# Expert up-projection weights of the MoE loop loaded in two column halves, each with its own semaphores and its own release point

A Trainium2 kernel in raw Bass, reviewed for correctness before it was run.

## The reference

~~~python
import math
import jax
import jax.numpy as jnp
from jax import lax
import numpy as np
D_MODEL = 1024
BATCH = 1
SEQ = 256
DEPTH = 1
DEC_BATCH = 1
DEC_SEQ = 32
PAST_LEN = 256
CHUNK = 64
HEAD_DIM = 64
ATTN_SCALE = HEAD_DIM ** -0.5
A_HEADS = 4
A_WIDTH = A_HEADS * HEAD_DIM
A_PREV_CHUNKS = 8
A_REACH = A_PREV_CHUNKS * CHUNK
A_REL_CLIP = 128
B_HEADS = 8
B_KV_HEADS = 2
B_GROUP = B_HEADS // B_KV_HEADS
B_WIDTH = B_HEADS * HEAD_DIM
B_KV_WIDTH = B_KV_HEADS * HEAD_DIM
B_WINDOW = 128
B_PREV_CHUNKS = B_WINDOW // CHUNK
T5_BUCKETS = 32
T5_MAX_DISTANCE = 128
C_CH = D_MODEL // 4
CONV_W = 31
MIX_WIDTH = A_WIDTH + B_WIDTH + C_CH
IN_PROJ_WIDTH = 3 * A_WIDTH + B_WIDTH + 2 * B_KV_WIDTH + 2 * C_CH
SPLIT_POINTS = (A_WIDTH, 2 * A_WIDTH, 3 * A_WIDTH, 3 * A_WIDTH + B_WIDTH,
                3 * A_WIDTH + B_WIDTH + B_KV_WIDTH, 3 * A_WIDTH + B_WIDTH + 2 * B_KV_WIDTH)
N_EXPERTS = 32
TOP_K = 4
D_FF = D_MODEL
SWIGLU_LIMIT = 7.0
SWIGLU_ALPHA = 1.702
EXPERT_BLOCK = 128
DEEPNORM_ALPHA = (2 * DEPTH) ** 0.25
DEEPNORM_BETA = (8 * DEPTH) ** -0.25
LN_EPS = 1e-5
NEG_INF = -1e30
kernel_name = 'hybrid_streaming_encoder_step'
def layer_norm(x, g, b):
    xf = x.astype(jnp.float32)
    mu = jnp.mean(xf, axis=-1, keepdims=True)
    var = jnp.mean(jnp.square(xf - mu), axis=-1, keepdims=True)
    y = (xf - mu) * lax.rsqrt(var + LN_EPS) * g.astype(jnp.float32) + b.astype(jnp.float32)
    return y.astype(x.dtype)
def chunk_band(x, n_prev):
    b, t = x.shape[:2]
    nc = t // CHUNK
    xc = x.reshape(b, nc, CHUNK, *x.shape[2:])
    xp = jnp.concatenate([jnp.zeros((b, n_prev, CHUNK) + x.shape[2:], x.dtype), xc], axis=1)
    idx = np.arange(nc)[:, None] + np.arange(n_prev + 1)[None, :]
    return xp[:, idx].reshape(b, nc, (n_prev + 1) * CHUNK, *x.shape[2:])
def band_valid(nc, n_prev):
    return (np.arange(nc)[:, None] - n_prev + np.arange((n_prev + 1) * CHUNK)[None, :] // CHUNK) >= 0
def band_rel(n_prev):
    return np.arange((n_prev + 1) * CHUNK)[None, :] - n_prev * CHUNK - np.arange(CHUNK)[:, None]
def cache_rel(n_cache, s):
    return np.concatenate([np.arange(n_cache) - n_cache, np.arange(s)])[None, :] - np.arange(s)[:, None]
def clipped_rel_bias(rel, table):
    idx = np.clip(rel, -A_REL_CLIP, A_REL_CLIP) + A_REL_CLIP
    return jnp.moveaxis(table[idx].astype(jnp.float32), -1, 0)
def t5_bucket(rel):
    nb = T5_BUCKETS // 2
    max_exact = nb // 2
    n = np.abs(rel)
    nf = np.maximum(n, 1).astype(np.float32)
    large = max_exact + (np.log(nf / max_exact) / math.log(T5_MAX_DISTANCE / max_exact)
                         * (nb - max_exact)).astype(np.int32)
    large = np.minimum(large, nb - 1)
    return np.where(rel > 0, nb, 0) + np.where(n < max_exact, n, large)
def t5_rel_bias(rel, table):
    return jnp.moveaxis(table[t5_bucket(rel)].astype(jnp.float32), -1, 0)
def sink_softmax(logits, sink):
    m = jnp.maximum(jnp.max(logits, axis=-1, keepdims=True), sink)
    e = jnp.exp(logits - m)
    return e / (jnp.sum(e, axis=-1, keepdims=True) + jnp.exp(sink - m))
def glu(g):
    a, gate = jnp.split(g, 2, axis=-1)
    return a * jax.nn.sigmoid(gate)
def project_heads(h, w_in):
    b, t = h.shape[:2]
    qa, ka, va, qb, kb, vb, g = jnp.split(h @ w_in, list(SPLIT_POINTS), axis=-1)
    heads = lambda a, n: a.reshape(b, t, n, HEAD_DIM)
    return (heads(qa, A_HEADS), heads(ka, A_HEADS), heads(va, A_HEADS),
            heads(qb, B_HEADS), heads(kb, B_KV_HEADS), heads(vb, B_KV_HEADS), glu(g))
def band_attention_a_prompt(q, k, v, table):
    b, t = q.shape[:2]
    nc = t // CHUNK
    qc = q.reshape(b, nc, CHUNK, A_HEADS, HEAD_DIM)
    kb, vb = chunk_band(k, A_PREV_CHUNKS), chunk_band(v, A_PREV_CHUNKS)
    logits = jnp.einsum('bcqhd,bckhd->bhcqk', qc, kb).astype(jnp.float32) * ATTN_SCALE
    logits = logits + clipped_rel_bias(band_rel(A_PREV_CHUNKS), table)[None, :, None]
    logits = jnp.where(band_valid(nc, A_PREV_CHUNKS)[None, None, :, None, :], logits, NEG_INF)
    p = jax.nn.softmax(logits, axis=-1).astype(v.dtype)
    return jnp.einsum('bhcqk,bckhd->bcqhd', p, vb).reshape(b, t, A_WIDTH)
def band_attention_a_sample(q, k_all, v_all, n_cache, table):
    b, s = q.shape[:2]
    logits = jnp.einsum('bqhd,bkhd->bhqk', q, k_all).astype(jnp.float32) * ATTN_SCALE
    logits = logits + clipped_rel_bias(cache_rel(n_cache, s), table)[None]
    p = jax.nn.softmax(logits, axis=-1).astype(v_all.dtype)
    return jnp.einsum('bhqk,bkhd->bqhd', p, v_all).reshape(b, s, A_WIDTH)
def window_attention_b_prompt(q, k, v, table, sinks):
    b, t = q.shape[:2]
    nc = t // CHUNK
    qc = q.reshape(b, nc, CHUNK, B_KV_HEADS, B_GROUP, HEAD_DIM)
    kb, vb = chunk_band(k, B_PREV_CHUNKS), chunk_band(v, B_PREV_CHUNKS)
    logits = jnp.einsum('bcqngd,bcknd->bngcqk', qc, kb).astype(jnp.float32) * ATTN_SCALE
    bias = t5_rel_bias(band_rel(B_PREV_CHUNKS), table).reshape(B_KV_HEADS, B_GROUP, CHUNK, -1)
    logits = logits + bias[None, :, :, None]
    logits = jnp.where(band_valid(nc, B_PREV_CHUNKS)[None, None, None, :, None, :], logits, NEG_INF)
    sink = sinks.astype(jnp.float32).reshape(B_KV_HEADS, B_GROUP)[None, :, :, None, None, None]
    p = sink_softmax(logits, sink).astype(v.dtype)
    return jnp.einsum('bngcqk,bcknd->bcqngd', p, vb).reshape(b, t, B_WIDTH)
def window_attention_b_sample(q, k_all, v_all, n_cache, table, sinks):
    b, s = q.shape[:2]
    qg = q.reshape(b, s, B_KV_HEADS, B_GROUP, HEAD_DIM)
    logits = jnp.einsum('bqngd,bknd->bngqk', qg, k_all).astype(jnp.float32) * ATTN_SCALE
    bias = t5_rel_bias(cache_rel(n_cache, s), table).reshape(B_KV_HEADS, B_GROUP, s, -1)
    logits = logits + bias[None]
    sink = sinks.astype(jnp.float32).reshape(B_KV_HEADS, B_GROUP)[None, :, :, None, None]
    p = sink_softmax(logits, sink).astype(v_all.dtype)
    return jnp.einsum('bngqk,bknd->bqngd', p, v_all).reshape(b, s, B_WIDTH)
def conv_module_tail(u_ext, conv_w, conv_b, ln_g, ln_b):
    y = lax.conv_general_dilated(u_ext, conv_w[:, None, :].astype(u_ext.dtype), window_strides=(1,),
                                 padding='VALID', dimension_numbers=('NWC', 'WIO', 'NWC'),
                                 feature_group_count=C_CH)
    return jax.nn.silu(layer_norm(y + conv_b, ln_g, ln_b))
def mixer_prompt(h, w_in, w_out, rel_a, t5_table, sinks, conv_w, conv_b, cln_g, cln_b):
    b, t = h.shape[:2]
    qa, ka, va, qb, kb, vb, u = project_heads(h, w_in)
    oa = band_attention_a_prompt(qa, ka, va, rel_a)
    ob = window_attention_b_prompt(qb, kb, vb, t5_table, sinks)
    u_ext = jnp.concatenate([jnp.zeros((b, CONV_W - 1, C_CH), u.dtype), u], axis=1)
    oc = conv_module_tail(u_ext, conv_w, conv_b, cln_g, cln_b)
    out = jnp.concatenate([oa, ob, oc], axis=-1) @ w_out
    na, nb = min(A_REACH, t), min(B_WINDOW, t)
    state = (ka[:, t - na:], va[:, t - na:], kb[:, t - nb:], vb[:, t - nb:], u_ext[:, -(CONV_W - 1):])
    return out, state
def mixer_sample(h, ca_k, ca_v, cb_k, cb_v, conv_state,
                 w_in, w_out, rel_a, t5_table, sinks, conv_w, conv_b, cln_g, cln_b):
    qa, ka, va, qb, kb, vb, u = project_heads(h, w_in)
    na, nb = ca_k.shape[1], cb_k.shape[1]
    ka_all = jnp.concatenate([ca_k, ka], axis=1)
    va_all = jnp.concatenate([ca_v, va], axis=1)
    kb_all = jnp.concatenate([cb_k, kb], axis=1)
    vb_all = jnp.concatenate([cb_v, vb], axis=1)
    oa = band_attention_a_sample(qa, ka_all, va_all, na, rel_a)
    ob = window_attention_b_sample(qb, kb_all, vb_all, nb, t5_table, sinks)
    u_ext = jnp.concatenate([conv_state, u], axis=1)
    oc = conv_module_tail(u_ext, conv_w, conv_b, cln_g, cln_b)
    out = jnp.concatenate([oa, ob, oc], axis=-1) @ w_out
    state = (ka_all[:, -na:], va_all[:, -na:], kb_all[:, -nb:], vb_all[:, -nb:], u_ext[:, -(CONV_W - 1):])
    return out, state
def moe_ffn(h, w_router, b_router, w_e_in, b_e_in, w_e_out, b_e_out):
    b, t, d = h.shape
    n_tok = b * t
    n_assign = n_tok * TOP_K
    tok = h.reshape(n_tok, d)
    logits = (tok @ w_router).astype(jnp.float32) + b_router.astype(jnp.float32)
    top_val, top_idx = lax.top_k(logits, TOP_K)
    gate = jax.nn.softmax(top_val, axis=-1)
    flat_e = top_idx.reshape(n_assign)
    order = jnp.argsort(flat_e)
    sorted_e = flat_e[order]
    counts = jnp.bincount(flat_e, length=N_EXPERTS)
    padded = (counts + EXPERT_BLOCK - 1) // EXPERT_BLOCK * EXPERT_BLOCK
    pad_end = jnp.cumsum(padded)
    pad_start = pad_end - padded
    grp_start = jnp.cumsum(counts) - counts
    slot_sorted = pad_start[sorted_e] + jnp.arange(n_assign) - grp_start[sorted_e]
    slot = jnp.zeros((n_assign,), jnp.int32).at[order].set(slot_sorted.astype(jnp.int32))
    n_blocks = -(-n_assign // EXPERT_BLOCK) + N_EXPERTS
    rows = jnp.zeros((n_blocks * EXPERT_BLOCK, d), tok.dtype).at[slot].set(jnp.repeat(tok, TOP_K, axis=0))
    block_e = jnp.minimum(jnp.searchsorted(pad_end, jnp.arange(n_blocks) * EXPERT_BLOCK, side='right'),
                          N_EXPERTS - 1)
    def expert_block(args):
        xb, e = args
        hid = xb @ w_e_in[e] + b_e_in[e]
        x_glu, x_lin = jnp.split(hid, 2, axis=-1)
        x_glu = jnp.minimum(x_glu, SWIGLU_LIMIT)
        x_lin = jnp.clip(x_lin, -SWIGLU_LIMIT, SWIGLU_LIMIT)
        act = x_glu * jax.nn.sigmoid(SWIGLU_ALPHA * x_glu) * (x_lin + 1.0)
        return act @ w_e_out[e] + b_e_out[e]
    out_rows = lax.map(expert_block, (rows.reshape(n_blocks, EXPERT_BLOCK, d), block_e))
    picked = out_rows.reshape(n_blocks * EXPERT_BLOCK, d)[slot].reshape(n_tok, TOP_K, d)
    y = jnp.einsum('nk,nkd->nd', gate.astype(picked.dtype), picked)
    return y.reshape(b, t, d)
def trunk_layer(x, c, mixer, w_ada, b_ada, ln_g, ln_b, w_router, b_router, w_e_in, b_e_in, w_e_out, b_e_out):
    mod = jax.nn.silu(c) @ w_ada + b_ada
    sh1, sc1, g1, sh2, sc2, g2 = jnp.split(mod[:, None, :], 6, axis=-1)
    mix, state = mixer(x * (1.0 + sc1) + sh1)
    x = layer_norm(DEEPNORM_ALPHA * x + g1 * mix, ln_g[0], ln_b[0])
    ffn = moe_ffn(x * (1.0 + sc2) + sh2, w_router, b_router, w_e_in, b_e_in, w_e_out, b_e_out)
    x = layer_norm(DEEPNORM_ALPHA * x + g2 * ffn, ln_g[1], ln_b[1])
    return x, state
def setup_inputs(seed: int = 0) -> dict:
    key = jax.random.key(seed)
    ks = jax.random.split(key, 32)
    f32 = jnp.float32
    def normal(k, shape, scale):
        return jax.random.normal(k, shape, f32) * scale
    a_cache = min(A_REACH, PAST_LEN)
    b_cache = min(B_WINDOW, PAST_LEN)
    return {
        'x_prompt': normal(ks[0], (BATCH, SEQ, D_MODEL), 1.0),
        'x_sample': normal(ks[1], (DEC_BATCH, DEC_SEQ, D_MODEL), 1.0),
        'cache_a_k': normal(ks[2], (DEPTH, DEC_BATCH, a_cache, A_HEADS, HEAD_DIM), 1.0),
        'cache_a_v': normal(ks[3], (DEPTH, DEC_BATCH, a_cache, A_HEADS, HEAD_DIM), 1.0),
        'cache_b_k': normal(ks[4], (DEPTH, DEC_BATCH, b_cache, B_KV_HEADS, HEAD_DIM), 1.0),
        'cache_b_v': normal(ks[5], (DEPTH, DEC_BATCH, b_cache, B_KV_HEADS, HEAD_DIM), 1.0),
        'state_conv': normal(ks[6], (DEPTH, DEC_BATCH, CONV_W - 1, C_CH), 0.5),
        'c_prompt': normal(ks[7], (BATCH, D_MODEL), 1.0),
        'c_sample': normal(ks[8], (DEC_BATCH, D_MODEL), 1.0),
        'w_in': normal(ks[9], (DEPTH, D_MODEL, IN_PROJ_WIDTH), D_MODEL ** -0.5),
        'w_out': normal(ks[10], (DEPTH, MIX_WIDTH, D_MODEL), MIX_WIDTH ** -0.5 * DEEPNORM_BETA),
        'rel_bias_a': normal(ks[11], (DEPTH, 2 * A_REL_CLIP + 1, A_HEADS), 0.1),
        't5_bias': normal(ks[12], (T5_BUCKETS, B_HEADS), 0.1),
        'sinks': normal(ks[13], (DEPTH, B_HEADS), 0.5),
        'conv_w': normal(ks[14], (DEPTH, CONV_W, C_CH), CONV_W ** -0.5),
        'conv_b': normal(ks[15], (DEPTH, C_CH), 0.02),
        'conv_ln_g': 1.0 + normal(ks[16], (DEPTH, C_CH), 0.05),
        'conv_ln_b': normal(ks[17], (DEPTH, C_CH), 0.02),
        'w_ada': normal(ks[18], (DEPTH, D_MODEL, 6 * D_MODEL), 0.5 * D_MODEL ** -0.5),
        'b_ada': normal(ks[19], (DEPTH, 6 * D_MODEL), 0.02),
        'ln_g': 1.0 + normal(ks[20], (DEPTH, 2, D_MODEL), 0.05),
        'ln_b': normal(ks[21], (DEPTH, 2, D_MODEL), 0.02),
        'w_router': normal(ks[22], (DEPTH, D_MODEL, N_EXPERTS), D_MODEL ** -0.5),
        'b_router': normal(ks[23], (DEPTH, N_EXPERTS), 0.01),
        'w_e_in': normal(ks[24], (DEPTH, N_EXPERTS, D_MODEL, 2 * D_FF), D_MODEL ** -0.5),
        'b_e_in': normal(ks[25], (DEPTH, N_EXPERTS, 2 * D_FF), 0.02),
        'w_e_out': normal(ks[26], (DEPTH, N_EXPERTS, D_FF, D_MODEL), D_FF ** -0.5 * DEEPNORM_BETA),
        'b_e_out': normal(ks[27], (DEPTH, N_EXPERTS, D_MODEL), 0.02),
    }
def reference(x_prompt, x_sample, cache_a_k, cache_a_v, cache_b_k, cache_b_v, state_conv,
              c_prompt, c_sample, w_in, w_out, rel_bias_a, t5_bias, sinks, conv_w, conv_b,
              conv_ln_g, conv_ln_b, w_ada, b_ada, ln_g, ln_b, w_router, b_router,
              w_e_in, b_e_in, w_e_out, b_e_out):
    xp, xs = x_prompt, x_sample
    states_p, states_s = [], []
    for l in range(DEPTH):
        mix_w = (w_in[l], w_out[l], rel_bias_a[l], t5_bias, sinks[l],
                 conv_w[l], conv_b[l], conv_ln_g[l], conv_ln_b[l])
        ffn_w = (w_ada[l], b_ada[l], ln_g[l], ln_b[l], w_router[l], b_router[l],
                 w_e_in[l], b_e_in[l], w_e_out[l], b_e_out[l])
        xp, sp = trunk_layer(xp, c_prompt, lambda h: mixer_prompt(h, *mix_w), *ffn_w)
        xs, ss = trunk_layer(
            xs, c_sample,
            lambda h: mixer_sample(h, cache_a_k[l], cache_a_v[l], cache_b_k[l], cache_b_v[l],
                                   state_conv[l], *mix_w),
            *ffn_w)
        states_p.append(sp)
        states_s.append(ss)
    a_k_p, a_v_p, b_k_p, b_v_p, conv_p = (jnp.stack(z) for z in zip(*states_p))
    a_k_s, a_v_s, b_k_s, b_v_s, conv_s = (jnp.stack(z) for z in zip(*states_s))
    return (xp, xs, a_k_p, a_v_p, b_k_p, b_v_p, conv_p, a_k_s, a_v_s, b_k_s, b_v_s, conv_s)
_drawn_inputs = setup_inputs
def setup_inputs(seed=0):
    import zlib
    import numpy as np
    out = dict(_drawn_inputs(seed))
    spreads = {}
    factors = {'rel_bias_a': 47.662,
     't5_bias': 38.113,
     'sinks': 64.0,
     'conv_b': 8.0,
     'conv_ln_g': 8.0,
     'conv_ln_b': 48.296,
     'b_router': 32.351,
     'b_e_in': 29.338,
     'b_e_out': 21.685}
    for name, (base, spread) in spreads.items():
        noise = np.random.default_rng([zlib.crc32(name.encode()), seed]).standard_normal(out[name].shape)
        drawn = base * np.exp(spread * noise) if base else spread * noise
        out[name] = jnp.asarray(drawn.astype(out[name].dtype))
    for name, factor in factors.items():
        out[name] = (out[name] * factor).astype(out[name].dtype)
    return out
~~~

## The kernel before

This version passed the check below.

Parts that the change does not touch are left out, as marked.

~~~python
import math
from contextlib import ExitStack
import numpy as np
import concourse.bass as bass
from concourse import mybir
F32 = mybir.dt.float32
BF16 = mybir.dt.bfloat16
I32 = mybir.dt.int32
ALU = mybir.AluOpType
ACT = mybir.ActivationFunctionType
AX_X = mybir.AxisListType.X
P = 128
D = 1024
DK = D // P
SEQ, DEC, PAST = 256, 32, 256
NTOK = SEQ + DEC
TS = [128, 128, 32]
T0 = [0, 128, 256]
GROUP = [0, 0, 1]
CHUNK = 64
HD = 64
SCALE = HD ** -0.5
AH, BH = 4, 8
A_CLIP = 128
BCACHE = 128
SA_K, SB_K = PAST + DEC, BCACHE + DEC
T5_BUCKETS, T5_MAX = 32, 128
C_CH = 256
CONV_W = 31
PADW = CONV_W - 1
U_S = PADW + SEQ
U_LEN = U_S + PADW + DEC
Y_LEN = U_LEN - PADW
NE, TOPK = 32, 4
SLOTS = 64
LIMIT = 7.0
SW_ALPHA = 1.702
ALPHA = 2 ** 0.25
EPS = 1e-5
NEG = -1e30
EXT = 512
# ... lines 42 to 53 left out
def hybrid_streaming_encoder_step(nc, x_prompt, x_sample, cache_a_k, cache_a_v, cache_b_k, cache_b_v, state_conv,
# ... lines 55 to 60 left out
    with ExitStack() as ctx:
        def sb(name, shape, dt=F32):
            return ctx.enter_context(nc.sbuf_tensor(name, shape, dt))
        def sem(name):
            return ctx.enter_context(nc.semaphore(name))
        W1 = [sb("w1_even", [P, DK * 2 * D]), sb("w1_odd", [P, DK * 2 * D])]
        W2 = sb("w2", [P, DK * D])
        w1v = [w[:, :].rearrange("p (k n) -> p k n", k=DK) for w in W1]
        w2v = W2[:, :].rearrange("p (k n) -> p k n", k=DK)
        XY = sb("xy", [P, 3, D])
        HB = sb("hb", [P, 3584])
        B3 = sb("b3", [96, 3 * D], BF16)
        MT = sb("mt", [P, 4096])
# ... lines 74 to 112 left out
        be_res = W2[0:32, 6324:7348]
        be_mid = W2[0:32, 7348:7860].bitcast(BF16)
        x1_fin = W1[0][:, 0:3072].rearrange("p (t d) -> p t d", t=3)
        g2b = W1[0][:, 3072:5120].rearrange("p (g d) -> p g d", g=2)
        lng2 = W1[0][:, 5120:6144]
        lnb2 = W1[0][:, 6144:7168]
        ident = sb("ident", [P, P])
        anti = sb("anti", [P, P])
        anti32 = sb("anti32", [P, P])
        upper = sb("upper", [P, P], BF16)
        ones = sb("ones", [P, P], BF16)
        eye3 = sb("eye3", [96, NE], BF16)
        iota = sb("iota", [P, 5 * 2 * SLOTS])
        cT = sb("cT", [P, 2, DK])
        scT = sb("scT", [P, DK, 2])
        csig = sb("csig", [P, 2, DK])
        modc = sb("modc", [P, 2, 2, DK])
        tabA = sb("tabA", [AH, 2 * A_CLIP + 1])
        tabB = sb("tabB", [BH, T5_BUCKETS])
        cwT = sb("cwT", [P, 2, 32])
        cbc = sb("cbc", [P, 2])
        nsink = sb("nsink", [P, BH])
        nsink_s = sb("nsink_s", [P, 2])
        stat = sb("stat", [P, 2, 2])
        dsink = sb("dsink", [P, 2, 2])
        esum = sb("esum", [P, 2, 2])
        esink = sb("esink", [P, 2, 2])
        rinv = sb("rinv", [P, 2])
        mx = sb("mx", [P, 2])
        bnst = sb("bnst", [P, 2, 6])
        bnmv = sb("bnmv", [P, 2])
        rstd = sb("rstd", [P, 1])
        wr = sb("wr", [P, DK, NE])
        brb = sb("brb", [P, NE])
        lg = sb("lg", [P, 3, NE])
        top8 = sb("top8", [P, 8])
        rt = sb("rt", [P, 4, NE])
        rs = sb("rs", [P, 4])
        maskb = sb("maskb", [P, 3, NE], BF16)
        maskf = sb("maskf", [P, 3, NE])
        gate = sb("gate", [P, 3, NE])
        rank = sb("rank", [P, 3, NE])
        cnt = sb("cnt", [1, 4, NE])
        cumf = sb("cumf", [1, NE + 3])
        cum = sb("cum", [1, NE + 3], I32)
        rkc = sb("rkc", [P, 3, 1])
        gtc = sb("gtc", [P, 3, 1])
        cstat = sb("cstat", [P, 3, 2])
        cstd = sb("cstd", [P, 3])
        sel = sb("sel", [96, 2, SLOTS], BF16)
        pick = sb("pick", [P, 3, SLOTS], BF16)
        gpick = sb("gpick", [P, 3, 2 * SLOTS])
        gpickT = sb("gpickT", [P, NTOK])
        bank = [ctx.enter_context(nc.psum_tensor(f"bank{j}", [P, 512], F32)) for j in range(8)]
        ld = {n: sem(f"ld_{n}") for n in (
            "c", "x", "cs", "ka", "kb", "v", "tabs", "cb", "cln", "sinks", "be", "wr", "ext", "toep", "wout",
            "brow", "final", "x1s")}
        ld_win = [sem(f"ld_win{j}") for j in range(4)]
        ld_ada = [sem("ld_ada0"), sem("ld_ada1")]
        ld_bada = [sem("ld_bada0"), sem("ld_bada1")]
        ld_w1 = [sem("ld_w1_even"), sem("ld_w1_odd")]
        ld_w2 = sem("ld_w2")
        st_mod = [sem("st_mod0"), sem("st_mod1")]
        st_out = sem("st_out")
        pool_chain, dve_chain, act_chain = sem("pool_chain"), sem("dve_chain"), sem("act_chain")
        consts_done, b3_done, ext_done, masks_done, cs_zero = (
            sem(n) for n in ("consts_done", "b3_done", "ext_done", "masks_done", "cs_zero"))
        csig_done, scT_done = sem("csig_done"), sem("scT_done")
        ada_done, mod_ready = sem("ada_done"), sem("mod_ready")
        tr_done, tr_used = sem("tr_done"), sem("tr_used")
        h1_ready = sem("h1_ready")
        proj_done, proj_used, gate_sig, u_ready = (sem(n) for n in ("proj_done", "proj_used", "gate_sig", "u_ready"))
        qk_copied = sem("qk_copied")
        conv_done, conv_var, conv_std, conv_z, conv_sig, conv_out = (
            sem(n) for n in ("conv_done", "conv_var", "conv_std", "conv_z", "conv_sig", "conv_out"))
        u_gated = sem("u_gated")
        kt_ready, ust_ready, ust_sent = sem("kt_ready"), sem("ust_ready"), sem("ust_sent")
        keys_ready = sem("keys_ready")
        log_done, negm_done, exp_done, prob_done = (sem(n) for n in ("log_done", "negm_done", "exp_done", "prob_done"))
        pT_done, pT_copied, o_done, o_copied = (sem(n) for n in ("pT_done", "pT_copied", "o_done", "o_copied"))
        op_done, op_used, ln_var, ln_std, x1_ready, h2_ready = (
            sem(n) for n in ("op_done", "op_used", "ln_var", "ln_std", "x1_ready", "h2_ready"))
        part1, part2, part3, res1, res2 = (sem(n) for n in ("part1", "part2", "part3", "res1", "res2"))
        h2T_done, h2T_copied, lg_done, mask_done, rank_done, cum_ready = (
            sem(n) for n in ("h2T_done", "h2T_copied", "lg_done", "mask_done", "rank_done", "cum_ready"))
        y_zero, moe_zero = sem("y_zero"), sem("moe_zero")
        m = {n: sem(f"m_{n}") for n in (
            "cur", "pick", "gath_a", "gath_b", "xT_a", "xT_b", "G", "glu", "sig", "gs", "c01", "y01", "L", "lin_a", "lin",
            "act_a", "act", "c2", "y2", "gT", "gT_copied", "T_a", "T_b", "aT_a", "aT_b", "S2", "out")}
        sel_ready, cur_ready, top_done, gexp_done = (sem(n) for n in ("sel_ready", "cur_ready", "top_done", "gexp_done"))
        fin_c, fin_y, fin_var, fin_std, fin_ready = (
            sem(n) for n in ("fin_c", "fin_y", "fin_var", "fin_std", "fin_ready"))
        block = ctx.enter_context(nc.Block())
        ATT = [("A", t, j) for t in range(2) for j in range(2)] + [("B", t, i) for t in range(2) for i in range(4)] \
            + [("SA", 2, 0), ("SB", 2, 0), ("SB", 2, 1)]
        NATT = len(ATT)
        PROJ = ["gg0", "ga0", "gg1", "ga1", "k0", "k1", "q0", "q1", "qb0", "qb1", "qb2", "qb3", "kb"]
        PIECE = {"g": 0, "k": 1, "q": 1, "qb": 2, "kb": 3}
        QK_AT = {"q0": 0, "q1": 1, "k0": 2, "k1": 3, "qb0": 4, "qb1": 5, "qb2": 6, "qb3": 7, "kb": 8}
        NPROJ = len(PROJ) + 3
        W_K, W_VA, W_QB, W_KB, W_VB, W_G = 256, 512, 768, 1280, 1408, 1536
        J_CS, J_KA, J_KB = 0, 1, 2
        J_M = 3
        J_H = 4
        J_Y = J_H + 6
        J_KT = J_Y + 2
        J_U = J_KT + 3
        J_Z = J_U + 1
        J_H2 = J_Z + 2
        N_OUT = 4 + 4 + 4 + 3
        def block_range(eng, i, p):
            lo = eng.value_load(cum[0:1, bass.ds(2 * i + p + 2, 1)], min_val=0, max_val=160)
            hi = eng.value_load(cum[0:1, bass.ds(2 * i + p + 3, 1)], min_val=1, max_val=160)
            return lo, hi
        def exps_through(s):
            return sum((1 if t == 2 else 2) + (kind in ("B", "SB")) for kind, t, _ in ATT[:s + 1])
        def probs_through(s):
            return sum(1 if t == 2 else 2 for _, t, _ in ATT[:s + 1])
        def logit_bank(s, h):
            return bank[(4, 2)[h] + s % 2]
        def keys_of(kind, t):
            return {"SA": SA_K, "SB": SB_K}.get(kind, P * (t + 1))
        @block.sync
        def _(sp):
            def ada_unit(u):
                pair, half = divmod(u, 2)
                if u >= 2:
                    sp.wait_ge(ada_done, u - 1)
                sp.dma_start(ring[:, u % 2], w_ada[0, 512 * half:512 * (half + 1), D * pair:D * (pair + 1)]
                             .rearrange("(k p) n -> p k n", p=P)).then_inc(ld_ada[u % 2], 16)
                if half == 0:
                    if pair >= 2:
                        sp.wait_ge(mod_ready, pair - 1)
                    for j in range(2):
                        src = b_ada[0:1, D * pair + 512 * j:D * pair + 512 * (j + 1)].to_broadcast([2, 512])
                        sp.dma_start(bada[32 * j:32 * j + 2, pair % 2, :], src).then_inc(ld_bada[pair % 2], 16)
            for u in range(4):
                ada_unit(u)
            wi = w_in[0].rearrange("(k p) n -> p k n", p=P)
            win = w1v[0]
            for piece, cols in ((0, [(W_G, 2048)]), (1, [(0, 512)]), (2, [(W_QB, W_KB)]), (3, [(W_VA, W_QB), (W_KB, W_G)])):
                for a, b in cols:
                    if piece == 2:
                        for h in range(BH):
                            to = a + HD * (2 * (h % 4) + h // 4)
                            sp.dma_start(win[:, :, to:to + HD], wi[:, :, a + HD * h:a + HD * (h + 1)]).then_inc(ld_win[piece], 16)
                    else:
                        sp.dma_start(win[:, :, a:b], wi[:, :, a:b]).then_inc(ld_win[piece], 16)
            for u in range(4, 12):
                ada_unit(u)
            sp.wait_ge(ust_sent, 32)
            sp.wait_ge(conv_z, 1)
            sp.wait_ge(b3_done, 1)
            wo = w_out[0]
            for j in (0, 1):
                sp.dma_start(w2v[:, j, :], wo[P * j:P * (j + 1), :]).then_inc(ld["wout"], 16)
            for hf in range(2):
                sp.dma_start(w2v[64 * hf:64 * hf + 64, 2:6, :], wo[256 + 256 * hf:512 + 256 * hf, :]
                             .rearrange("(i p) n -> p i n", p=64)).then_inc(ld["wout"], 16)
            for j in (6, 7):
                sp.dma_start(w2v[:, j, :], wo[P * j:P * (j + 1), :]).then_inc(ld["wout"], 16)
            sp.wait_ge(ada_done, 12)
            sp.wait_ge(st_mod[0], 2 * 32)
            sp.wait_ge(st_mod[1], 2 * 32)
            for dst, at in ((g1b, 2), (sh2b, 3), (sc2b, 4)):
                sp.dma_start(dst[:, 0, :], mod_dram[0:1, D * at:D * (at + 1)].to_broadcast([P, D])).then_inc(ld["brow"], 16)
                sp.dma_start(dst[0:32, 1, :], mod_dram[1:2, D * at:D * (at + 1)].to_broadcast([32, D])).then_inc(ld["brow"], 16)
            sp.dma_start(lng, ln_g[0, 0:1, :].to_broadcast([P, D])).then_inc(ld["brow"], 16)
            sp.dma_start(lnb, ln_b[0, 0:1, :].to_broadcast([P, D])).then_inc(ld["brow"], 16)
            def load_w1(par, e):
                src = w_e_in[0, e] if isinstance(e, int) else w_e_in[0, bass.ds(e, 1)].rearrange("a d n -> (a d) n")
                src = src.rearrange("(k p) n -> p k n", p=P)
                for j in range(4):
                    sp.dma_start(w1v[par][:, 2 * j:2 * j + 2, :], src[:, 2 * j:2 * j + 2, :]).then_inc(ld_w1[par], 16)
            def load_w2(e):
                src = w_e_out[0, e] if isinstance(e, int) else w_e_out[0, bass.ds(e, 1)].rearrange("a d n -> (a d) n")
                src = src.rearrange("(k p) n -> p k n", p=P)
                for j in range(2):
                    sp.dma_start(w2v[:, 4 * j:4 * j + 4, :], src[:, 4 * j:4 * j + 4, :]).then_inc(ld_w2, 16)
            sp.wait_ge(proj_done, NPROJ)
            load_w1(0, 0)
            sp.wait_ge(op_done, 3)
            load_w2(0)
            sp.wait_ge(h2_ready, 3)
            sp.wait_ge(part3, 3)
            sp.wait_ge(st_out, 16 * (N_OUT - 3))
            load_w1(1, 1)
            sp.wait_ge(cum_ready, 1)
            def freed(e):
                return sp.snap(sp.value_load(cum[0:1, bass.ds(e + 3, 1)], min_val=1, max_val=160) + 1,
                               min_val=2, max_val=161)
            with sp.Fori(0, NE // 2 - 1) as i:
                v = freed(2 * i)
                w = freed(2 * i + 1)
                sp.wait_ge(m["L"], v)
                load_w1(0, 2 * i + 2)
                sp.wait_ge(m["S2"], v)
                load_w2(2 * i + 1)
                sp.wait_ge(m["L"], w)
                load_w1(1, 2 * i + 3)
                sp.wait_ge(m["S2"], w)
                load_w2(2 * i + 2)
            v = sp.snap(sp.value_load(cum[0:1, NE + 1:NE + 2], min_val=1, max_val=160) + 1, min_val=2, max_val=161)
            sp.wait_ge(m["S2"], v)
            load_w2(NE - 1)
            for t in range(3):
                sp.dma_start(x1_fin[0:TS[t], t, :], x1_dram[T0[t]:T0[t] + TS[t], :]).then_inc(ld["final"], 16)
            sp.dma_start(g2b[:, 0, :], mod_dram[0:1, 5 * D:6 * D].to_broadcast([P, D])).then_inc(ld["final"], 16)
            sp.dma_start(g2b[0:32, 1, :], mod_dram[1:2, 5 * D:6 * D].to_broadcast([32, D])).then_inc(ld["final"], 16)
            sp.dma_start(lng2, ln_g[0, 1:2, :].to_broadcast([P, D])).then_inc(ld["final"], 16)
            sp.dma_start(lnb2, ln_b[0, 1:2, :].to_broadcast([P, D])).then_inc(ld["final"], 16)
            for t in range(3):
                sp.wait_ge(fin_ready, t + 1)
                dst = y_prompt[0, T0[t]:T0[t] + P, :] if t < 2 else y_sample[0]
                sp.dma_start(dst, x1_fin[0:TS[t], t, :]).then_inc(st_out, 16)
            sp.wait_ge(st_out, 16 * N_OUT)
        @block.gpsimd
        def _(pool):
            count = [0]
            def link(ins):
                count[0] += 1
                ins.then_inc(pool_chain, 1)
                pool.wait_ge(pool_chain, count[0])
            g = nc.gpsimd
            g.memset(cs, 0.0).then_inc(cs_zero, 1)
            for tile in (ident, anti, anti32):
                link(g.memset(tile[:, :], 0.0))
            link(g.memset(upper[:, :], 1.0))
            link(g.memset(eye3[:, :], 0.0))
            g.memset(ones[:, :], 1.0).then_inc(consts_done, 1)
            link(g.affine_select(out=ident[:, :], in_=ident[:, :], compare_op=ALU.not_equal, fill=1.0, base=0,
                                 pattern=[[-1, P]], channel_multiplier=1))
            link(g.affine_select(out=anti[:, :], in_=anti[:, :], compare_op=ALU.not_equal, fill=1.0, base=-(P - 1),
                                 pattern=[[1, P]], channel_multiplier=1))
            a32 = anti32[:, :].rearrange("p (b j) -> p b j", b=4)
            link(g.affine_select(out=a32, in_=a32, compare_op=ALU.not_equal, fill=1.0, base=-31,
                                 pattern=[[-32, 4], [1, 32]], channel_multiplier=1))
            link(g.affine_select(out=upper[:, :], in_=upper[:, :], compare_op=ALU.is_ge, fill=0.0, base=-1,
                                 pattern=[[1, P]], channel_multiplier=-1))
            for j in range(3):
                link(g.affine_select(out=eye3[:, :], in_=eye3[:, :], compare_op=ALU.not_equal, fill=1.0, base=-32 * j,
                                     pattern=[[-1, NE]], channel_multiplier=1))
            g.iota(iota[:, :], pattern=[[SLOTS, 5], [0, 2], [1, SLOTS]], base=0, channel_multiplier=0,
                   allow_small_or_imprecise_dtypes=True).then_inc(consts_done, 1)
            extA = MT[0:AH, 0:EXT]
            extB = MT[0:BH, EXT:2 * EXT]
            pool.wait_ge(ld["tabs"], 32)
            g.tensor_copy(extA[:, 0:256], tabA[:, 0:1].to_broadcast([AH, 256])).then_inc(ext_done, 1)
            g.tensor_copy(extA[:, 256:512], tabA[:, 0:256]).then_inc(ext_done, 1)
            for a, b, bk in t5_runs():
                g.tensor_copy(extB[:, a:b], tabB[:, bk:bk + 1].to_broadcast([BH, b - a])).then_inc(ext_done, 1)
            g.memset(uext[:, :, 0:PADW], 0.0).then_inc(masks_done, 1)
            pool.wait_ge(ld["be"], 32)
            for j in range(3):
                c = slice(D * j, D * (j + 1))
                link(g.tensor_copy(B3[0:32, c], be_src[:, c]))
                link(g.tensor_tensor(be_res, be_src[:, c], B3[0:32, c], ALU.subtract))
                link(g.tensor_copy(be_mid, be_res))
                link(g.tensor_copy(B3[32:64, c], be_mid))
                link(g.tensor_tensor(be_res, be_res, be_mid, ALU.subtract))
# ... lines 373 to 391 left out
        def _(eng):
# ... lines 393 to 422 left out
            eng.dma_start(brb[:, :], b_router[0:1, :].to_broadcast([P, NE])).then_inc(ld["wr"], 16)
            for src, dst, n in ((cache_a_k, o_ak_s, PAST), (cache_a_v, o_av_s, PAST), (cache_b_k, o_bk_s, BCACHE), (cache_b_v, o_bv_s, BCACHE)):
                eng.dma_start(dst[0, 0, 0:n - DEC].rearrange("p h d -> p (h d)"), src[0, 0, DEC:n].rearrange("p h d -> p (h d)"))\
                   .then_inc(st_out, 16)
            eng.wait_ge(ld["c"], 32)
# ... lines 428 to 465 left out
            for t in range(3):
                a.activation(zsig[0:TS[t], t, :], zrow[0:TS[t], t, :], ACT.Sigmoid).then_inc(conv_sig, 1)
            def dma_out(dst, src):
                eng.dma_start(dst, src).then_inc(st_out, 16)
            dma_out(o_av_p[0, 0].rearrange("(t p) h d -> p t (h d)", p=P), vtok[:, 0:2, 0:256])
            dma_out(o_bv_p[0, 0].rearrange("p h d -> p (h d)"), vtok[:, 1, 256:384])
# ... lines 472 to 547 left out
            def moe(p, lo, hi):
                with eng.Fori(lo, hi) as n:
                    n1 = eng.snap(n + 1)
                    n2 = eng.snap(n + 2)
                    eng.wait_ge(m["gath_a"], n2)
                    eng.wait_ge(m["L"], n1)
# ... lines 554 to 576 left out
        def _(dve):
# ... lines 578 to 602 left out
            def add_mod(pair):
# ... lines 604 to 610 left out
                for j in range(2):
                    r = slice(32 * j, 32 * j + 2)
                    ins = v.scalar_tensor_tensor(out=modr[r, pair % 2, :], in0=bank[pair % 2][r, :], scalar=one,
                                                 in1=bada[r, pair % 2, :], op0=ALU.add, op1=ALU.add)
# ... lines 615 to 731 left out
            def copy_o(s):
# ... lines 733 to 738 left out
                else:
                    r = slice(64 * j, 64 * j + 64)
                    ins = v.tensor_copy(hT[r, 2:6, SEQ:NTOK], bank[7][r, 0:P].rearrange("p (i q) -> p i q", i=4))
                ins.then_inc(o_copied, 1)
# ... lines 743 to 779 left out
            for t in range(3):
                n = TS[t]
                dve.wait_ge(lg_done, t + 1)
                L = lg[0:n, t, :]
# ... lines 784 to 829 left out
            def moe(p, e, lo, hi):
                free = dve.snap(dve.value_load(cum[0:1, bass.ds(e + 1, 1)], min_val=0, max_val=160) + 1,
                                min_val=1, max_val=161)
                picked = dve.snap(lo + 1)
                e1 = dve.snap(e + 1)
                dve.wait_ge(m["S2"], free)
                v.tensor_scalar(sel[:, p, :], eye3[:, bass.ds(e, 1)].to_broadcast([96, SLOTS]), 1.0, None, ALU.mult)\
# ... lines 837 to 839 left out
                v.tensor_scalar(gtc[:, :, :], gate[:, :, bass.ds(e, 1)], 1.0, None, ALU.mult).then_inc(cur_ready, 1)
                e2 = dve.snap(2 * e1)
                with dve.Fori(lo, hi) as n:
                    n1 = dve.snap(n + 1)
                    n2 = dve.snap(n + 2)
                    at = nc.s_assert_within(dve.snap((n - lo) * (2 * SLOTS)), 0, 4 * 2 * SLOTS, skip_runtime_bounds_check_because="an expert has at most five blocks")
                    dve.wait_ge(cur_ready, e2)
                    dve.wait_ge(m["gath_b"], n1)
# ... lines 848 to 878 left out
            with dve.Fori(0, NE // 2) as i:
                for p in range(2):
                    moe(p, dve.snap(2 * i + p, min_val=0, max_val=NE - 1), *block_range(dve, i, p))
            total = dve.snap(dve.value_load(cum[0:1, NE + 2:NE + 3], min_val=32, max_val=160) + 1, min_val=33, max_val=161)
            dve.wait_ge(m["y01"], total)
            dve.wait_ge(m["y2"], total)
# ... lines 885 to 897 left out
        def _(pe):
# ... lines 899 to 918 left out
            def ada(u):
                pair, half = divmod(u, 2)
                pe.wait_ge(ld_ada[u % 2], 16 * (u // 2 + 1))
                if half == 0 and pair >= 2:
                    pe.wait_ge(mod_ready, pair - 1)
                for q in range(4):
                    k = 4 * half + q
                    for j in range(2):
                        ins = mm(bank[pair % 2][32 * j:32 * j + 2, :], scT[:, k, :], ring[:, u % 2, q, 512 * j:512 * (j + 1)],
# ... lines 928 to 940 left out
            for t in range(3):
                for j in range(2):
# ... lines 943 to 946 left out
                    ins.then_inc(tr_done, 1)
            win = w1v[0]
            pe.wait_ge(tr_used, J_H + 6)
            for n, name in enumerate(PROJ + ["v0", "v1", "v2"]):
# ... lines 951 to 1008 left out
            def logits(s):
# ... lines 1010 to 1014 left out
                if t < 2:
                    for h in range(2):
# ... lines 1017 to 1019 left out
                        mm(out, anti[:, :], bias, start=True, stop=False)
                        r = slice(64 * h, 64 * h + 64)
                        q, k = (j, 2 + j) if kind == "A" else (4 + j, 8)
                        ins = mm(out, qkT[r, q, P * t:P * (t + 1)], qkT[r, k, 0:nk], start=False, stop=True)
                else:
                    mm(ps[:, 0:nk], anti32[:, :], bias_sa if kind == "SA" else bias_sb[:, j, :], start=True, stop=False,
                       skip_group_check=True)
                    for h in range(4):
                        if kind == "SA":
                            r = slice(64 * (h % 2), 64 * (h % 2) + 64)
                            q, keys = qkT[r, h // 2, SEQ:NTOK], kT_s[r, h // 2, :]
                        else:
                            r = slice(64 * j, 64 * j + 64)
                            q, keys = qkT[r, 4 + h, SEQ:NTOK], kbT_s[r, :]
                        ins = mm(ps[32 * h:32 * h + 32, 0:nk], q, keys, start=False, stop=True, skip_group_check=True)
# ... lines 1035 to 1083 left out
            logits(0)
            for s in range(NATT):
                if s + 1 < NATT:
                    logits(s + 1)
                if s < 8:
                    ada(4 + s)
                transpose_p(s)
                values(s)
            pe.wait_ge(ld["wout"], 6 * 16)
            pe.wait_ge(o_copied, NATT)
            pe.wait_ge(tr_used, J_Z + 2)
            pe.wait_ge(mod_ready, 6)
            for t in range(2):
                for j in range(2):
                    for k in range(DK):
                        ins = mm(bank[4 + 2 * t + j][:, :], hT[:, k, P * t:P * (t + 1)], w2v[:, k, 512 * j:512 * (j + 1)],
                                 start=(k == 0), stop=(k == DK - 1))
                ins.then_inc(op_done, 1)
            for k in range(DK):
                for j in range(2):
                    ins = mm(bank[0][32 * j:32 * j + 32, :], hT[:, k, SEQ:NTOK], w2v[:, k, 512 * j:512 * (j + 1)],
                             start=(k == 0), stop=(k == DK - 1))
            ins.then_inc(op_done, 1)
            pe.wait_ge(ld["wr"], 32)
            for t in range(3):
                n = TS[t]
                pe.wait_ge(h2_ready, t + 1)
                for j in range(2):
                    if t >= 1:
                        pe.wait_ge(h2T_copied, 2 * t + j - 1)
                    for q in range(4):
                        k = 4 * j + q
                        ins = nc.tensor.transpose(bank[2 + j][:, P * q:P * q + n], h2rows[t][0:n, P * k:P * (k + 1)], ident[0:n, 0:n])
                    ins.then_inc(h2T_done, 1)
                pe.wait_ge(h2T_copied, 2 * t + 2)
                for k in range(DK):
                    ins = mm(bank[(1, 6, 7)[t]][0:n, 0:NE], hT[:, k, T0[t]:T0[t] + n], wr[:, k, :], start=(k == 0), stop=(k == DK - 1))
                ins.then_inc(lg_done, 1)
            pe.wait_ge(mask_done, 3)
            for t in range(3):
                n = TS[t]
                out = bank[1][0:n, 128 + NE * t:128 + NE * (t + 1)]
                for b in range(t):
                    mm(out, ones[:, 0:n], maskb[:, b, :], start=(b == 0), stop=False)
                mm(out, upper[0:n, 0:n], maskb[0:n, t, :], start=(t == 0), stop=True)
            for t in range(3):
                ins = mm(bank[1][0:1, 256:256 + NE], ones[0:TS[t], 0:1], maskb[0:TS[t], t, :], start=(t == 0), stop=(t == 2))
            ins.then_inc(rank_done, 1)
            pe.wait_ge(cum_ready, 1)
            pe.wait_ge(b3_done, 1)
            for name in ("gath_a", "gath_b", "G", "c01", "L", "c2", "gT", "T_a", "T_b", "S2"):
                pe.sem_inc(m[name], 1)
            tiles = ((0, (3, 4)), (1, (5, 0)), (2, (6, 7)))
            def combine(t, banks):
                for h in range(2):
                    ins = mm(bank[banks[h]][0:TS[t], :], gpickT[64 * h:64 * h + 64, T0[t]:T0[t] + TS[t]], outb[64 * h:64 * h + 64, :],
                             start=True, stop=True)
                return ins
            def moe(p, i, lo, hi):
                e1 = pe.snap(2 * i + (p + 1))
                w1 = pe.snap(64 * i + 64)
                w2 = pe.snap(64 * i + 32 * (p + 1))
                w1t, w2t = w1v[p], w2v
                with pe.Fori(lo, hi) as n:
                    n1 = pe.snap(n + 1)
                    n2 = pe.snap(n + 2)
                    pe.wait_ge(m["y01"], n1)
                    pe.wait_ge(m["pick"], n2)
                    for k in range(DK):
                        if k == 4:
                            pe.wait_ge(m["lin"], n1)
                        out = bank[0 if k < 4 else 2][:, SLOTS * (k % 4):SLOTS * (k % 4 + 1)]
                        for t in range(2):
                            for j in range(3):
                                mm(out, hb[:, t, j, P * k:P * (k + 1)], pick[:, t, :], start=(t == 0 and j == 0), stop=False)
                        ins = mm(out, hb_s[0:96, P * k:P * (k + 1)], pick[0:96, 2, :], start=False, stop=True)
                        if k == 3:
                            ins.then_inc(m["gath_a"], 1)
                    ins.then_inc(m["gath_b"], 1)
                    def up(bk, first, done):
                        for h in range(2):
                            mm(bank[bk][64 * h:64 * h + 64, :], sel[:, p, :], B3[:, first + 512 * h:first + 512 * (h + 1)],
                               start=True, stop=False)
                        for k in range(DK):
                            if bk == 1 and k == 0:
                                pe.wait_ge(m["xT_a"], n2)
                                pe.wait_ge(ld_w1[p], w1)
                            if bk == 1 and k == 4:
                                pe.wait_ge(m["xT_b"], n2)
                            for h in range(2):
                                ins = mm(bank[bk][64 * h:64 * h + 64, :], xT[:, SLOTS * k:SLOTS * (k + 1)],
                                         w1t[:, k, first + 512 * h:first + 512 * (h + 1)], start=False, stop=(k == DK - 1))
                        ins.then_inc(m[done], 1)
                    pe.wait_ge(m["out"], n1)
                    pe.wait_ge(m["gT_copied"], n1)
                    pe.wait_ge(m["aT_b"], n1)
                    combine(*tiles[0])
                    pe.wait_ge(sel_ready, e1)
                    up(1, 0, "G")
                    pe.wait_ge(m["y2"], n1)
                    combine(*tiles[1]).then_inc(m["c01"], 1)
                    up(2, D, "L")
                    combine(*tiles[2]).then_inc(m["c2"], 1)
                    pe.wait_ge(m["y01"], n2)
                    for t in range(3):
                        ins = nc.tensor.transpose(bank[5][:, T0[t]:T0[t] + TS[t]], gpick[0:TS[t], t, :], ident[0:TS[t], 0:TS[t]])
                    ins.then_inc(m["gT"], 1)
                    for j in range(4):
                        if j % 2 == 0:
                            pe.wait_ge(m["act_a" if j == 0 else "act"], n2)
                        ins = nc.tensor.transpose(bank[3 if j < 2 else 1][:, P * (j % 2):P * (j % 2 + 1)], act[:, P * j:P * (j + 1)], ident[:, :])
                        if j == 1:
                            ins.then_inc(m["T_a"], 1)
                    ins.then_inc(m["T_b"], 1)
                    for h in range(2):
                        mm(bank[4][64 * h:64 * h + 64, :], sel[:, p, :], B3[:, 2 * D + 512 * h:2 * D + 512 * (h + 1)],
                           start=True, stop=False)
                    for j in range(4):
                        if j == 0:
                            pe.wait_ge(m["aT_a"], n2)
                            pe.wait_ge(ld_w2, w2)
                        if j == 2:
                            pe.wait_ge(m["aT_b"], n2)
                        for k in (j, 4 + j):
                            for h in range(2):
                                ins = mm(bank[4][64 * h:64 * h + 64, :], aT[:, P * j + SLOTS * (k // 4):P * j + SLOTS * (k // 4) + SLOTS],
                                         w2t[:, k, 512 * h:512 * (h + 1)], start=False, stop=(j == 3 and k == 7))
                    ins.then_inc(m["S2"], 1)
            with pe.Fori(0, NE // 2) as i:
                for p in range(2):
                    moe(p, i, *block_range(pe, i, p))
            total = pe.snap(pe.value_load(cum[0:1, NE + 2:NE + 3], min_val=32, max_val=160) + 1, min_val=33, max_val=161)
            pe.wait_ge(m["out"], total)
            pe.wait_ge(m["gT_copied"], total)
            pe.wait_ge(m["y2"], total)
            for t, banks in tiles:
                combine(t, banks).then_inc(fin_c, 1)
_OUTS = [(1, SEQ, D), (1, DEC, D), (1, 1, 256, AH, HD), (1, 1, 256, AH, HD), (1, 1, 128, 2, HD), (1, 1, 128, 2, HD),
         (1, 1, PADW, C_CH), (1, 1, 256, AH, HD), (1, 1, 256, AH, HD), (1, 1, 128, 2, HD), (1, 1, 128, 2, HD), (1, 1, PADW, C_CH)]
def kernel(x_prompt, x_sample, cache_a_k, cache_a_v, cache_b_k, cache_b_v, state_conv, c_prompt, c_sample, w_in, w_out,
           rel_bias_a, t5_bias, sinks, conv_w, conv_b, conv_ln_g, conv_ln_b, w_ada, b_ada, ln_g, ln_b, w_router, b_router,
           w_e_in, b_e_in, w_e_out, b_e_out):
    import numpy as _np
    import concourse.bacc as _bacc
    from concourse.bass_utils import run_bass_kernel_spmd as _run
    ins = dict(x_prompt=x_prompt, x_sample=x_sample, cache_a_k=cache_a_k, cache_a_v=cache_a_v, cache_b_k=cache_b_k,
               cache_b_v=cache_b_v, state_conv=state_conv, c_prompt=c_prompt, c_sample=c_sample, w_in=w_in, w_out=w_out,
# ... lines 1231 to 1235 left out
    for name, a in ins.items():
        a = _np.ascontiguousarray(a)
        arrays[f"in_{name}"] = a
        args.append(nc.dram_tensor(f"in_{name}", a.shape, mybir.dt.from_np(a.dtype), kind="ExternalInput").ap())
    for i, shape in enumerate(_OUTS):
        args.append(nc.dram_tensor(f"out_{i}", shape, F32, kind="ExternalOutput").ap())
    args.append(nc.dram_tensor("mod_rows", (2, 6 * D), F32, kind="Internal").ap())
    args.append(nc.dram_tensor("ext_rows", (AH + BH, EXT), F32, kind="Internal").ap())
    args.append(nc.dram_tensor("x1_rows", (NTOK, D), F32, kind="Internal").ap())
# ... lines 1245 to 1248 left out
~~~

## The change

Each expert's `w_e_in` matrix is brought in as a GLU half (columns 0 to 1023) and a linear half (columns 1024 to 2047), each as two DMAs counted on its own per-parity semaphore. The tensor engine waits for the GLU half before `up(1, 0, "G")` and for the linear half only before `up(2, D, "L")`. The sync engine refills the GLU half as soon as the last block's `G` matmuls are done, instead of waiting for `L`. This starts the next prefetch earlier and lets the first up-projection begin with half the matrix in place.

~~~diff
--- before.py
+++ after.py
@@ -169,9 +169,10 @@
             "brow", "final", "x1s")}
         ld_win = [sem(f"ld_win{j}") for j in range(4)]
         ld_ada = [sem("ld_ada0"), sem("ld_ada1")]
         ld_bada = [sem("ld_bada0"), sem("ld_bada1")]
-        ld_w1 = [sem("ld_w1_even"), sem("ld_w1_odd")]
+        ld_glu = [sem("ld_glu_even"), sem("ld_glu_odd")]
+        ld_lin = [sem("ld_lin_even"), sem("ld_lin_odd")]
         ld_w2 = sem("ld_w2")
         st_mod = [sem("st_mod0"), sem("st_mod1")]
         st_out = sem("st_out")
         pool_chain, dve_chain, act_chain = sem("pool_chain"), sem("dve_chain"), sem("act_chain")
@@ -278,39 +279,46 @@
                 sp.dma_start(dst[:, 0, :], mod_dram[0:1, D * at:D * (at + 1)].to_broadcast([P, D])).then_inc(ld["brow"], 16)
                 sp.dma_start(dst[0:32, 1, :], mod_dram[1:2, D * at:D * (at + 1)].to_broadcast([32, D])).then_inc(ld["brow"], 16)
             sp.dma_start(lng, ln_g[0, 0:1, :].to_broadcast([P, D])).then_inc(ld["brow"], 16)
             sp.dma_start(lnb, ln_b[0, 0:1, :].to_broadcast([P, D])).then_inc(ld["brow"], 16)
-            def load_w1(par, e):
+            def load_w1(par, e, half):
                 src = w_e_in[0, e] if isinstance(e, int) else w_e_in[0, bass.ds(e, 1)].rearrange("a d n -> (a d) n")
                 src = src.rearrange("(k p) n -> p k n", p=P)
-                for j in range(4):
-                    sp.dma_start(w1v[par][:, 2 * j:2 * j + 2, :], src[:, 2 * j:2 * j + 2, :]).then_inc(ld_w1[par], 16)
+                c = slice(D * half, D * (half + 1))
+                for j in range(2):
+                    sp.dma_start(w1v[par][:, 4 * j:4 * j + 4, c], src[:, 4 * j:4 * j + 4, c]).then_inc((ld_glu, ld_lin)[half][par], 16)
             def load_w2(e):
                 src = w_e_out[0, e] if isinstance(e, int) else w_e_out[0, bass.ds(e, 1)].rearrange("a d n -> (a d) n")
                 src = src.rearrange("(k p) n -> p k n", p=P)
                 for j in range(2):
                     sp.dma_start(w2v[:, 4 * j:4 * j + 4, :], src[:, 4 * j:4 * j + 4, :]).then_inc(ld_w2, 16)
             sp.wait_ge(proj_done, NPROJ)
-            load_w1(0, 0)
+            load_w1(0, 0, 0)
+            load_w1(0, 0, 1)
             sp.wait_ge(op_done, 3)
             load_w2(0)
             sp.wait_ge(h2_ready, 3)
             sp.wait_ge(part3, 3)
             sp.wait_ge(st_out, 16 * (N_OUT - 3))
-            load_w1(1, 1)
+            load_w1(1, 1, 0)
+            load_w1(1, 1, 1)
             sp.wait_ge(cum_ready, 1)
             def freed(e):
                 return sp.snap(sp.value_load(cum[0:1, bass.ds(e + 3, 1)], min_val=1, max_val=160) + 1,
                                min_val=2, max_val=161)
             with sp.Fori(0, NE // 2 - 1) as i:
                 v = freed(2 * i)
                 w = freed(2 * i + 1)
+                sp.wait_ge(m["G"], v)
+                load_w1(0, 2 * i + 2, 0)
                 sp.wait_ge(m["L"], v)
-                load_w1(0, 2 * i + 2)
+                load_w1(0, 2 * i + 2, 1)
                 sp.wait_ge(m["S2"], v)
                 load_w2(2 * i + 1)
+                sp.wait_ge(m["G"], w)
+                load_w1(1, 2 * i + 3, 0)
                 sp.wait_ge(m["L"], w)
-                load_w1(1, 2 * i + 3)
+                load_w1(1, 2 * i + 3, 1)
                 sp.wait_ge(m["S2"], w)
                 load_w2(2 * i + 2)
             v = sp.snap(sp.value_load(cum[0:1, NE + 1:NE + 2], min_val=1, max_val=160) + 1, min_val=2, max_val=161)
             sp.wait_ge(m["S2"], v)
@@ -1140,9 +1148,9 @@
                              start=True, stop=True)
                 return ins
             def moe(p, i, lo, hi):
                 e1 = pe.snap(2 * i + (p + 1))
-                w1 = pe.snap(64 * i + 64)
+                w1 = pe.snap(32 * i + 32)
                 w2 = pe.snap(64 * i + 32 * (p + 1))
                 w1t, w2t = w1v[p], w2v
                 with pe.Fori(lo, hi) as n:
                     n1 = pe.snap(n + 1)
@@ -1166,9 +1174,11 @@
                                start=True, stop=False)
                         for k in range(DK):
                             if bk == 1 and k == 0:
                                 pe.wait_ge(m["xT_a"], n2)
-                                pe.wait_ge(ld_w1[p], w1)
+                                pe.wait_ge(ld_glu[p], w1)
+                            if bk == 2 and k == 0:
+                                pe.wait_ge(ld_lin[p], w1)
                             if bk == 1 and k == 4:
                                 pe.wait_ge(m["xT_b"], n2)
                             for h in range(2):
                                 ins = mm(bank[bk][64 * h:64 * h + 64, :], xT[:, SLOTS * k:SLOTS * (k + 1)],
~~~

## The check

The check is the build for the chip, then a run in the instruction-level simulator with its race detector on. The run must end, and the outputs must be finite and agree with the reference within bounds. The ways it can end:

A. it passes
B. a data race: two accesses to the same memory (SBUF, PSUM or DRAM) that nothing orders, a PSUM bank conflict among them
C. a semaphore race: a wait that different increments can meet, or an increment or clear that is not ordered with a wait and can change what the wait sees
D. deadlock or hang: instructions wait on each other for ever, whether the build finds the cycle, the simulator stops, or the run times out
E. NaN or inf turns up in an output or on the way
F. wrong values: finite, but they differ from the reference by more than the check allows
G. a read of memory that was never written or still holds another tile's data, or an access out of bounds
H. the build refuses the kernel: no space, an operand or instruction that the hardware rules do not allow, or a check of the builder such as low-precision accumulation
I. the chip stops the program with an error

## The review, before the run

**Half boundaries against readers.** This is the riskiest point, because the GLU half is now overwritten while `up(2, ...)` is still running. `up(1, 0, "G")` reads `w1t[:, k, first + 512 * h:...]` with `first=0`, so columns 0..1023 for all eight k. `up(2, D, "L")` reads 1024..2047. The loader writes `c = slice(D * half, D * (half + 1))` for k 0..3 and 4..7. The halves are disjoint, each is fully written, and no later matmul of the expert reads the GLU columns.

**Release of the GLU half.** `sp.wait_ge(m["G"], v)` uses `v = cum[e+3] + 1`. `block_range` runs expert e over `n` in `[cum[e+2], cum[e+3])`. `G` is in the list that gets `pe.sem_inc(m[name], 1)`, then gains one per block, on the last matmul of `up(1, ...)`. After expert e's last block it is exactly `cum[e+3] + 1`; one block earlier it is one short. PE matmuls complete in order, so the increment covers every earlier read of that half. The `L` wait releases the linear half by the same arithmetic.

**Load counts.** Each half is two DMAs of 16, so 32 per expert on `ld_glu[p]` and 32 on `ld_lin[p]`. Expert 2i+p is load number i+1 of its parity, and `w1 = 32 * i + 32` matches: 32 for the preloads, 64 after trip 0, 512 at i=15. `Fori(0, NE // 2 - 1)` reaches experts 30 and 31 on trip 14.

**Mixed increments.** Expert e+2's GLU loads are issued only after `G` of expert e, which PE reaches only after its `ld_glu[p]` wait was met in full. The linear half holds the same way through `L`. Two loads' increments therefore never share one wait. Later blocks of an expert repeat a wait already met.

**Deadlock.** SP now waits G, L, S2 for expert 2i, then G, L, S2 for 2i+1. PE raises them in that order. Before waiting on `G` of 2i+1, SP has issued `load_w2(2i + 1)`, which the earlier blocks of that expert need. Both halves of `W1[1]` for that expert were issued a trip earlier. No wait depends on a load issued after it.

**Reuse outside the loop.** The first loads keep their guards: `proj_done` for the even buffer; `h2_ready`, `part3` and `st_out` for the odd one. Both halves are issued behind the same waits, so any ordering PE gained through `ld_w1` still comes through `ld_glu`. The final `x1_fin`, `g2b`, `lng2` and `lnb2` loads overwrite `W1[0]` after `S2` of expert 30. PE reaches that only after both load waits and both reads, given at least one block per expert; the total's `min_val=32` is consistent with that, and the earlier version relied on it too. The weights fill all 16384 columns of each `W1`, so any MoE scratch placed there would alias them.

**PE waits.** The `ld_lin` wait stands after the bias matmuls into bank 2 and before the first use of `w1t`. Waiting inside an accumulation group already happens with `xT_b`. Banks, flags and order of matmuls are unchanged, so numerics are too.

**Build.** Source and destination patterns are [128, 4, 1024] with unit inner step, like the sliced `w_ada` load. There are still 12 dynamic DMAs per trip, and `v` and `w` are the same two snapped values. Two more semaphores bring the count to roughly 125 of the 256 on the core, of which some are reserved. Every visible use of `ld_w1` is replaced.

The least trusted place is the early GLU refill under `G`, since it removes the slack `L` gave; the exact count closes it. A leftover `ld_w1` in omitted lines is the other small doubt.

Chances: A 94%, B 2%, C 1%, D 1%, E 0.3%, F 0.5%, G 0.4%, H 0.6%, I 0.2%.

Forecast: A

## The result

The version passed the check.

## Why

The version passed the build and the simulated run with the race detector on. The diff and the printed code around it show why each risky place holds.

**Early refill of the GLU half.** This is the new overlap: SP overwrites columns 0 to 1023 while `up(2, D, "L")` may still be reading the same tensor. The columns are disjoint. The loader uses `c = slice(D * half, D * (half + 1))`, and `up` reads `w1t[:, k, first + 512 * h:first + 512 * (h + 1)]` with `first` at 0 or at D. A split by `k` under the same release rule would have failed, because `up(2, ...)` still needs every `k` after `G`. Not run.

**The release value.** `block_range` gives expert e the blocks from `cum[e+2]` up to, but not including, `cum[e+3]`. `pe.sem_inc(m[name], 1)` starts `G` at 1, and each block adds one through `ins.then_inc(m[done], 1)`. The count is therefore `cum[e+3] + 1` only after the expert's last block, which is what `freed(e)` returns. Without the `+ 1`, the refill could start after the last-but-one block and race with the last block's matmuls. Not run.

**The load counts.** Each half is two DMAs of 16, so one expert adds 32. `w1 = pe.snap(32 * i + 32)` gives 32 for the preloads and 512 at i = 15.

Suppose the old `64 * i + 64` had stayed. SP comes first in the code: the preload brings `ld_glu[0]` to 32, then SP stops at `sp.wait_ge(m["G"], v)`, ahead of the next even load. PE comes later in the code: it would stop at `pe.wait_ge(ld_glu[p], w1)` for 64, ahead of the matmuls that raise `G`. SP would wait for PE and PE for SP. Not run.

**Separate semaphores.** Both halves of an expert can be in flight together, as in the two preloads. With one semaphore, a wait for 32 could be met by increments from the linear half while GLU rows were missing. `(ld_glu, ld_lin)[half][par]` rules that out. Successive experts do not mix either, since the refill needs `G` (or `L`), which PE reaches only after the previous load's full count.

**Order of SP's waits.** SP waits G, L, S2 for the even expert, then the same for the odd one, and PE raises them in that order. `load_w2(2 * i + 1)` is issued before SP waits on the odd expert's `G`. Were it placed after that wait, an odd expert with two blocks would stall: PE would need the second matrix to finish block one, and `G` would lack block two. Not run.

**End of the loop.** The final loads into `W1[0]` still follow `S2` of expert 30, past both of its load waits and all its reads. This needs at least one block per expert. The computation of `cum` is in omitted lines; `min_val=32` on the total agrees with it.

The pass does not show any gain in speed, nor that every routing of tokens to experts was tried.

## On a chip

DMA timing on a chip may differ from the simulator's, so refills may land earlier or later against the matmuls; by the code, the full-count waits and the releases on `G` and `L` cover either case. The Trainium skill's DMA page says that only the full increment means the data has landed, which is what PE waits for. Whether the split saves time on a chip is not shown.

## The review in hindsight

The forecast was right. Two steps decided it. One was matching the columns read by each `up` call against the loader's slice, which showed that nothing reads the GLU half after `G`. The other was counting `G` from its initial `sem_inc` to `cum[e+3] + 1`, which showed the release to be exact.

The review also walked SP's G, L, S2 waits against PE's order, and noted that `load_w2(2 * i + 1)` comes before the odd expert's `G` wait. That closed the deadlock suspicion.

It named two dependencies that the printed lines do not settle: no leftover `ld_w1` in omitted lines, and at least one block per expert, which it took as given. The pass rules out a leftover use that would stop the build, and fits the block count. No real flaw stands out in the review.

## What to carry to other kernels

When a buffer's release is moved earlier by splitting it, check that the split follows the consumer's reading order: nothing may read the released part after the new signal. Recount each load semaphore from the number of DMAs it now receives, over the preload and the last trip. Give parts that are waited for separately and can be in flight together their own semaphores, since DMA increments on a shared one do not say which transfer has landed. Then walk the producer's new wait order against the order in which the consumer raises its signals.
